# A change to a kernel

A Trainium2 kernel in raw Bass. Each change is traced through the code before it is run; then its result is given, and at the end why.

## The inputs

From the reference program:

~~~python
D_MODEL = 1024
BATCH = 1
SEQ = 256
DEPTH = 2
GRID_W = 64
Q_BLOCK = 128
HEAD_DIM = 64
ROPE_THETA = 10000.0
EPS = 1e-6
NEG_INF = -1e30
A_HEADS = 8
A_KV_HEADS = 2
B_HEADS = 8
B_BRANCHES = ((128, 1), (512, 4), (2048, 16))
NUM_BUCKETS = 32
REL_MAX_DISTANCE = 1024
C_HEADS = 16
C_Q_RANK = 256
C_KV_RANK = 128
C_NOPE_DIM = 64
C_ROPE_DIM = 32
C_V_DIM = 64
D_FF = 4 * D_MODEL
A_Q_W = A_HEADS * HEAD_DIM
A_KV_W = A_KV_HEADS * HEAD_DIM
B_W = B_HEADS * HEAD_DIM
AB_IN_W = A_Q_W + 2 * A_KV_W + 3 * B_W
AB_OUT_IN = A_Q_W + B_W
C_DOWN_W = C_Q_RANK + C_KV_RANK + C_ROPE_DIM
C_QK_DIM = C_NOPE_DIM + C_ROPE_DIM
C_OUT_IN = C_HEADS * C_V_DIM
N_EVEN = (DEPTH + 1) // 2
N_ODD = DEPTH // 2
N_EVEN_2 = (DEPTH + 1) // 2
N_ODD_2 = DEPTH // 2
MIX_WIDTH = D_MODEL
HALF = MIX_WIDTH // 2
ML_HEADS = 4
ML_HD = HALF // ML_HEADS
ML_CHUNK = 64
FOX_HEADS = 8
FOX_HD = HALF // FOX_HEADS
FOX_QBLOCK = 128
SSM_HEADDIM = 64
SSM_HEADS = HALF // SSM_HEADDIM
SSM_GROUPS = 2
SSM_CONV = 4
def setup_inputs(seed=0):
    out = dict(first_inputs(seed))
    for name, value in second_inputs(seed + 1).items():
        if name != "x":
            out[name + "_2"] = value
    return out
def setup_inputs(seed=0):
    import zlib
    import numpy as np
    out = dict(_drawn_inputs(seed))
    spreads = {}
    factors = {'norm_mix_g': 7.033,
     'a_q_norm_g': 8.0,
     'a_k_norm_g': 8.0,
     'c_q_norm_g': 8.0,
     'c_kv_norm_g': 8.0,
     'ev_ml_norm_2': 8.0,
     'od_conv_b_2': 8.0,
     'od_d_skip_2': 8.0,
     'od_ssm_norm_2': 8.0,
     'od_pool_b_2': 8.0,
     'od_pool_scale_2': 3.003,
     'ffn_conv_b_2': 6.512}
    for name, (base, spread) in spreads.items():
        noise = np.random.default_rng([zlib.crc32(name.encode()), seed]).standard_normal(out[name].shape)
        drawn = base * np.exp(spread * noise) if base else spread * noise
        out[name] = __import__('jax').numpy.asarray(drawn.astype(out[name].dtype))
    for name, factor in factors.items():
        out[name] = (out[name] * factor).astype(out[name].dtype)
    return out
~~~

## The kernel

This version passes the check below. Parts that the changes do not touch are left out, as marked.

~~~python
import math
from contextlib import ExitStack
import numpy as np
import concourse.bass as bass
import concourse.mybir as mybir
F32 = mybir.dt.float32
F32R = mybir.dt.float32r
ACT = mybir.ActivationFunctionType
ALU = mybir.AluOpType
AX = mybir.AxisListType
P = 128
T = 256
TT = T // P
# ... lines 14 to 23 left out
CW = 2048
# ... lines 25 to 51 left out
def build(nc, x, stream, params, consts, onehot, logc, relb, evb_row, ln_rows, pool_w, pool_mat, vec_row, vec_scratch, out):
    with ExitStack() as ctx:
# ... lines 54 to 56 left out
        def S(name):
            if name not in sems:
                sems[name] = ctx.enter_context(nc.semaphore(name))
            return sems[name]
        bank = [ctx.enter_context(nc.psum_tensor(f"bank{b}", [P, 512], F32)) for b in range(8)]
# ... lines 62 to 65 left out
        xs_hi, xs_lo = xs[:, :, 0, :], xs[:, :, 1, :]
# ... lines 67 to 109 left out
        ef = carve(5120, "p (k t) -> p k t", t=T)
        ve = carve(2048, "p (s n) -> p s n", s=TT)
        evb = yb.rearrange("p k t -> p (k t)")[:, 0:1024]
        rowsE = carve(2048, "p (k t) -> p k t", t=T)
# ... lines 114 to 140 left out
        r_bc, eps_s, r_col = rstd[:, :], mu[:, :], small[:, 60:62]
        deviation, inverse, offset, inv_y = (stats[:, 24 + 2 * n:26 + 2 * n] for n in range(4))
        moments = [stats[:, 32 + 2 * t:34 + 2 * t] for t in range(TT)]
        def token_pair(n, t):
            return h[:, 2 * n:2 * n + 2, t * P:(t + 1) * P]
# ... lines 146 to 154 left out
        def pc(name, i=0, rows=P):
            return par[0:rows, COL[name] + i:COL[name] + i + 1]
        def cc(name, n, rows=P):
            return con[0:rows, CC[name]:CC[name] + n]
        eye, ones = cc("eye", 128), cc("ones", 128)
        def over(ap, n, where=1):
            if where == 1:
                return ap.unsqueeze(1).to_broadcast([ap.shape[0], n, ap.shape[1]])
            return ap.unsqueeze(2).to_broadcast([ap.shape[0], ap.shape[1], n])
# ... lines 164 to 173 left out
        turn = [0]
        rotating = [7]
        gate, gate_free = bank[6:8], {}
        made = {}
        def claim(pe, key):
            while turn[0] % 8 >= rotating[0]:
                turn[0] += 1
            b = turn[0] % 8
            turn[0] += 1
            return claim_bank(pe, key, b)
# ... lines 184 to 190 left out
        def filled(ins, key):
            b = made[key][0]
            fcount[b] += 1
            ins.then_inc(S(f"bank{b}_filled"), 1)
            made[key][2:] = [f"bank{b}_filled", fcount[b]]
        def filled_by_chunk(key, c):
            made[key][2:] = ["chunk_used", c + 1]
        def full(eng, key):
            b, _, s, n = made[key]
            eng.wait_ge(S(s), n)
            return bank[b]
        def drained(ins, key):
            return ins.then_inc(S(f"bank{made[key][0]}_drained"), 1)
        def evacuated(eng, key):
            b, n, _, _ = made[key]
            eng.wait_ge(S(f"bank{b}_drained"), n)
# ... lines 207 to 211 left out
        def _(pe):
# ... lines 213 to 218 left out
            def three(out, lh, ll, rh, rl, start, stop):
                mm(out, lh, rh, start=start, stop=False, skip_group_check=True)
                mm(out, lh, rl, start=False, stop=False, skip_group_check=True)
                return mm(out, ll, rh, start=False, stop=stop, skip_group_check=True)
            def dense(name, rows, first=0, tiles=2, wait=None, pairs=False, tiles_in=tuple(range(8)), between=lambda i: None,
# ... lines 224 to 247 left out
            def dense_beside(name, rows, first=0, wait=None, tiles_in=tuple(range(8)), turn=None):
# ... lines 249 to 284 left out
            def last_half(name, i, src, wait, sums=lambda: None):
# ... lines 286 to 296 left out
                for t in range(TT):
# ... lines 298 to 302 left out
                    o2 = claim(pe, (name, 1, 2 + t))
# ... lines 304 to 493 left out
            def half(ap, i):
                return ap[64 * (i % 2):64 * (i % 2) + 64]
# ... lines 496 to 573 left out
            def ab_step(p):
# ... lines 575 to 579 left out
                if p < 4:
                    pair_scores("AB", p, lambda i: half(qa, i)[:, i // 2, :], lambda i: half(qa, i)[:, 4, :])
                elif p < 8:
                    pair_scores("AB", p, lambda i: half(qb, i)[:, i // 2 - 4, :], lambda i: half(qb, i)[:, i // 2, :])
# ... lines 584 to 613 left out
                if p == 8:
                    turn[0] += 4
# ... lines 616 to 623 left out
            def opened(name, wait, banks, sums):
                for i in range(4):
# ... lines 626 to 630 left out
                    for j in range(8):
# ... lines 632 to 634 left out
                        for k in range(2):
                            last = three(o[:, j % 2 * T:(j % 2 + 1) * T], hi[:, k, j, :], lo[:, k, j, :], xs_hi[:, 2 * i + k, :],
                                         xs_lo[:, 2 * i + k, :], start=(i == 0 and k == 0 and j % 2 == 0), stop=(i == 3 and k == 1))
                        if i == 3 and j in (1, 3, 5):
                            filled(last, (name, j // 2))
                    used_up(last)
                filled_by_chunk((name, 3), c)
            turn[0] += 4
            opened("up0", "n1", (6, 0, 5, 1), lambda: token_sums(1))
            dense("up0", 6, first=4)
            dense_beside("up0", 16, first=6)
# ... lines 646 to 656 left out
            filled(last, "c_ssq")
            def uq(n):
# ... lines 659 to 661 left out
                for j in range(2):
                    s = slice((2 * (n % 4) + j) * P, (2 * (n % 4) + j + 1) * P)
                    for k in range(2):
                        last = three(o[:, j * T:(j + 1) * T], hi[:, k, s], lo[:, k, s], xc_hi[:, k, :],
                                     xc_lo[:, k, :], start=(k == 0), stop=(k == 1))
                if n % 4 == 3:
                    used_up(last)
                    filled_by_chunk(("uq", n), c)
                else:
                    filled(last, ("uq", n))
            def kn(n):
                hi, lo = (x.rearrange("p a b -> p (a b)") for x in chunk(START["c_ukv"]))
                o = claim(pe, ("kn", n))
                for j in range(2):
                    s = slice((2 * n + j) * P, (2 * n + j + 1) * P)
                    last = three(o[:, j * T:(j + 1) * T], hi[:, s], lo[:, s], xc_hi[:, 2, :], xc_lo[:, 2, :],
                                 start=True, stop=True)
                filled(last, ("kn", n))
            def c_values(n):
# ... lines 681 to 683 left out
                for t in range(TT):
                    s = slice(t * P, (t + 1) * P)
                    o = claim(pe, ("vc", t, n))
                    last = three(o[:, :], xc_hi[:, 2, s], xc_lo[:, 2, s], hi[:, w], lo[:, w], start=True, stop=True)
                    if (t, n) == (1, 1):
                        used_up(last)
                        filled_by_chunk(("vc", t, n), c)
                    else:
                        filled(last, ("vc", t, n))
            def c_step(p):
# ... lines 694 to 723 left out
                if p >= 2:
                    if p == 9:
                        turn[0] += 4
# ... lines 727 to 731 left out
            turn[0] += -turn[0] % 8
# ... lines 733 to 742 left out
            turn[0] += 4
            opened("up1", "n3", (6, 0, 5, 1), lambda: token_sums(3))
            dense("up1", 6, first=4)
            dense_beside("up1", 16, first=6)
            down("down1", 32, HT["up1"], 2, {})
# ... lines 748 to 751 left out
            def scores(i):
                o = claim(pe, ("mS", i))
                mm(o[:, 0:T], ef[:, 4 + i, 0:P], ef[:, i, :], start=True, stop=True)
                filled(mm(o[:, T + P:2 * T], ef[:, 4 + i, P:T], ef[:, i, P:T], start=True, stop=True), ("mS", i))
                o = claim(pe, ("mH", i))
                filled(mm(o[:, 0:T], eye[0:4, i:i + 1].to_broadcast([4, P]), rowsE[0:4, 2, :], start=True, stop=True),
                       ("mH", i))
            def numerators(i):
# ... lines 760 to 763 left out
                filled(mm(o[:, P:T], ve[:, 1, i * P:(i + 1) * P], m[:, T:T + P], start=False, stop=True,
# ... lines 765 to 772 left out
            def variances():
# ... lines 774 to 778 left out
                filled(last, "m_rows")
            def factors():
                pe.wait_ge(S("m_factors"), 1)
                for n in range(2):
                    o = claim(pe, ("mR", n))
                    for j in range(2):
                        last = mm(o[:, j * T:(j + 1) * T], eye[0:4, 2 * n + j:2 * n + j + 1].to_broadcast([4, P]),
                                  rowsE[0:4, 5, :], start=True, stop=True)
                    filled(last, ("mR", n))
            def first_heads():
                pe.wait_ge(S("rows_ready"), 1)
                o = claim(pe, "g_cols")
                for s in range(TT):
                    last = nc.tensor.transpose(o[:, 4 * s:4 * s + 4], rowsE[0:4, 1, s * P:(s + 1) * P], eye[0:4, 0:4])
                filled(last, "g_cols")
# ... lines 794 to 798 left out
                scores(2 + i)
            dense("ev_mo", 2, between=lambda i: first_heads() if i == 0 else None, after=heads_between)
            token_major("ev_fv", 1, None)
            numerators(2)
            numerators(3)
            def fox_tile(n, j):
                c = START["ev_fqk"] + n
                hi, lo = chunk(c)
                o = claim(pe, ("ev_fqk", n)) if j == 0 else bank[made[("ev_fqk", n)][0]]
                s = slice(j * P, (j + 1) * P)
                for k in range(8):
                    last = three(o[:, j * T:(j + 1) * T], hi[:, k, s], lo[:, k, s], xs_hi[:, k, :], xs_lo[:, k, :],
                                 start=(k == 0), stop=(k == 7))
# ... lines 812 to 819 stand in the diff
                        for t in range(TT):
                            s = slice(t * P, (t + 1) * P)
                            last = nc.tensor.transpose(o[:, j * T + t * P:j * T + (t + 1) * P], h[:, 2 * n + j, s], eye)
                    filled(last, ("h_turn", n))
            def fox_step(p):
# ... lines 825 to 831 stand in the diff
                    fox_tile(p + 1, 0)
                elif p == 3:
                    rows_of_h()
                else:
                    half_piece("ev_out", 0, 2, (xm_hi, xm_lo))
# ... lines 837 to 854 left out
            for p in range(5):
                if p == 1:
                    evacuated(pe, "m_rows")
                    rotating[0] = 8
                fox_step(p)
            half_piece("ev_out", 0, 6, (xm_hi, xm_lo))
            half_piece("ev_out", 0, 7, (xm_hi, xm_lo))
            last_half("ev_out", 5, (xf_hi, xf_lo), "fx")
            keep_gate_banks("fup0")
            dense_beside("fup0", 22, wait="n5", turn=5)
            down_by_tokens("fdown0", 22, HT["fup0"], 6)
            rotating[0] = 8
            dense("dt", 1, wait="n6", tiles=1, pairs=True, turn=6)
            dense("od_xbc", 4)
            pe.wait_ge(S("rowsO_ready"), 1)
            o = claim(pe, "o_cols")
            for s in range(TT):
                nc.tensor.transpose(o[:, 16 * s:16 * s + 8], rowsO[0:8, 0, s * P:(s + 1) * P], eye[0:8, 0:8])
                last = nc.tensor.transpose(o[:, 16 * s + 8:16 * s + 16], rowsO[0:8, 1, s * P:(s + 1) * P], eye[0:8, 0:8])
            filled(last, "o_cols")
            pe.wait_ge(S("xbc_ready"), 2)
            for s in range(TT):
                o = claim(pe, ("xT", s))
                for k in range(4):
                    last = nc.tensor.transpose(o[:, k * P:(k + 1) * P], xbc[:, k, s * P:(s + 1) * P], eye)
                filled(last, ("xT", s))
            token_major("od_pool", 1, None)
            pe.wait_ge(S("xbc_ready"), 4)
            for g in range(2):
                o = claim(pe, ("cb", g))
                mm(o[:, 0:T], xbc[:, 4 + g, 0:P], xbc[:, 6 + g, :], start=True, stop=True)
                filled(mm(o[:, T:T + P], xbc[:, 4 + g, P:T], xbc[:, 6 + g, P:T], start=True, stop=True), ("cb", g))
            def decays(i):
                o = claim(pe, ("oA", i))
                filled(mm(o[:, 0:T], eye[0:8, i:i + 1].to_broadcast([8, P]), rowsO[0:8, 1, :], start=True, stop=True),
# ... lines 890 to 914 left out
            for n in range(2):
# ... lines 916 to 922 left out
                filled(last, ("pooled", n))
            def after_z(i):
                next_heads(i)
                if i == 0:
                    for n in range(2):
# ... lines 928 to 932 left out
                        filled(last, ("pool", n))
# ... lines 934 to 939 left out
            def gated_sums():
# ... lines 941 to 946 left out
                filled(last, "y_ssq")
            last_half("od_out", 7, (xs_hi, xs_lo), "ssm", gated_sums)
            keep_gate_banks("fup1")
            dense_beside("fup1", 22, wait="n7", turn=7)
            down_by_tokens("fdown1", 22, HT["fup1"], 8)
        @block.scalar
        def _(act):
            af = nc.scalar.activation
            chain = [0]
            def link(ins):
                chain[0] += 1
                ins.then_inc(S("act_chain"), 1)
                act.wait_ge(S("act_chain"), chain[0])
            def cut(c):
# ... lines 961 to 965 left out
                af(w_hi[:, c % CUT].rearrange("p a b -> p (a b)"), raw[:, c % RAW, :], ACT.Copy)\
                    .then_inc(S("w_hi_ready"), 1)
            warmed = [0]
            def warm(func):
                w = warmed[0]
                warmed[0] += 1
                af(scrap[:, w:w + 1], pc("one"), func)
            def chunks_and_root(name, total, first=0):
                for c in range(first, total - 1):
                    cut(START[name] + c + AHEAD)
                warm(ACT.Sqrt)
            def high_pair(n, src, g):
                for j in range(2):
                    ins = af(xs_hi[:, 2 * n + j, :], src[:, j * T:(j + 1) * T], ACT.Copy,
                             scale=pc(g[0], g[1] + 2 * n + j))
                ins.then_inc(S("xs_hi"), 1)
            def square_pair(n, src):
                af(sums[:, :] if n == 0 else squares, src, ACT.Square).then_inc(S("pair_squared"), 1)
            def sum_parts(key, n, i, g, wait):
                act.wait_ge(S("pair_added"), 4 * (i - 1) + n + 1)
                o = bank[made[key][0]]
# ... lines 987 to 992 stand in the diff
                    cut(START[name] + c + AHEAD)
                    if c in ends:
                        n = ends.index(c)
                        sum_parts((name, n), n, i, g, wait)
            def pair_exps(name, p, base, scale=lambda i, t: 1.0):
                for i in (2 * p, 2 * p + 1):
# ... lines 999 to 1001 left out
                    for t in range(TT):
                        ins = af(prob4[b % 4][:, t * T:(t + 1) * T], o[:, t * T:(t + 1) * T], ACT.Exp,
                                 bias=small[:, 2 * (b % 4) + t:2 * (b % 4) + t + 1], scale=scale(i, t),
# ... lines 1005 to 1009 left out
            def pair_copies(name, p, base, probT=probT, behind=0):
                for e in range(2):
# ... lines 1012 to 1014 left out
                    drained(af(probT[:, e, :], o[:, :], ACT.Copy), (name, "T", 2 * p + e))
            def pair_high(name, p, dst, xs0):
                o = full(act, (name, "O", p))
                af(dst[:, xs0 + p, :], o[:, 0:T], ACT.Copy).then_inc(S("xs_hi"), 1)
            def root_of_sums(i):
                o = full(act, ("ssq", i))
                if i in (0, 4):
                    af(r_col, o[:, T:T + 2], ACT.Sqrt, bias=pc("eps_rms"), scale=1.0 / D)
                af(std[:, :], o[:, 0:T], ACT.Sqrt, bias=pc("eps_rms"), scale=1.0 / D).then_inc(S("rooted"), 1)
            def norm(i):
                g, b, p0 = ln_par(i)
                def affine(n):
                    act.wait_ge(S("first_turned"), 4 * (i - 5) + n + 1)
                    o = bank[made[("turn", i, n)][0]]
                    for j in range(2):
                        k = 2 * n + j
                        ins = af(o[:, j * T:j * T + P], o[:, j * T:j * T + P], ACT.Identity, bias=pc(b, p0 + k), scale=pc(g, p0 + k))
                    ins.then_inc(S("affine_act"), 1)
                for t in range(TT):
                    act.wait_ge(S("variance"), 2 * (i - 5) + t + 1)
                    af(deviation[:, t:t + 1], moments[t][:, 1:2], ACT.Sqrt, bias=pc("eps_ln")).then_inc(S("deviated"), 1)
# ... lines 1036 to 1038 left out
                    factor = dict(bias=offset[:, t:t + 1], scale=inverse[:, t:t + 1])
# ... lines 1040 to 1045 left out
                    for n in range(4):
                        src = token_pair(n, 0) if n < 2 else by_tile(o[:, (n - 2) * T:(n - 1) * T])
                        ins = af(token_pair(n, 0), src, ACT.Identity, **factor)
# ... lines 1049 to 1058 left out
                for n in range(4):
                    o = full(act, ("turn", i, n))
                    af(xs_hi[:, 2 * n:2 * n + 2, :], o[:, :].rearrange("p (a b) -> p a b", a=2), ACT.Copy).then_inc(S("xs_hi"), 1)
                    if n == 1:
                        cut(START[{5: "fup0", 6: "dt", 7: "fup1"}[i]] - 1 + AHEAD)
            def mlp(name, opened=False):
                hb = HT[name]
                def high(i):
                    act.wait_ge(S("squared"), SQ[name] + i + 1)
                    af(hT_hi[:, 2 * i:2 * i + 2, :].rearrange("p a b -> p (a b)"), bank[made[(name, i)][0]][:, :],
                       ACT.Copy).then_inc(S("hidden_hi"), 1)
# ... lines 1070 to 1086 left out
            def gated(name, layer):
                def first(i):
# ... lines 1089 to 1091 left out
                    for j in range(2):
                        t = 22 * j + i
                        af(gate[i % 2][:, j * T:(j + 1) * T], tb[:, i % 2, j * T:(j + 1) * T], ACT.Identity,
                           bias=pc("fcb", 44 * layer + t), scale=pc("fcw", 132 * layer + 88 + t)).then_inc(S("tap2"), 1)
# ... lines 1096 to 1098 left out
                for i in range(23):
# ... lines 1100 to 1102 left out
                    if i >= 1:
# ... lines 1104 to 1106 left out
                        af(hT_hi[:, a, :], gate[a % 2][:, 0:T], ACT.Copy).then_inc(S("hidden_hi"), 1)
                    if i < 22:
                        first(i)
# ... lines 1110 to 1117 left out
            def pair_of_h(n):
                return h[:, 2 * n:2 * n + 2, :].rearrange("p a b -> p (a b)")
            cut(0)
            act.wait_ge(S("par_loaded"), 16)
            for n in range(4):
                act.wait_ge(S(f"x{n // 2}_loaded"), 16)
                high_pair(n, pair_of_h(n), ("mix_g", 0))
            square_pair(0, pair_of_h(0))
            square_pair(1, pair_of_h(1))
            cut(1)
            act.wait_ge(S("squares_free"), 1)
            square_pair(2, pair_of_h(2))
            cut(2)
            act.wait_ge(S("squares_free"), 2)
            square_pair(3, pair_of_h(3))
            warm(ACT.Sqrt)
            act.wait_ge(S("const_loaded"), 16 * 5)
            for n, (table, g) in enumerate([("cosA", "ak_g"), ("sinA", "ak_gs"), ("cosA", "aq_g"), ("sinA", "aq_gs")]):
                at = (n + 2) % 4
                ins = af(lg[:, at // 2, at % 2 * T:(at % 2 + 1) * T], cc(table, T), ACT.Copy, scale=pc(g))
# ... lines 1138 to 1153 left out
            act.dma_start(vec_scratch, vec_row.unsqueeze(1).to_broadcast([8, 32, 512])).then_inc(S("vec_stored"), 16)
            cut(START["vb"] + AHEAD)
            act.wait_ge(S("r_mean"), 1)
            af(r_q, r_q, ACT.Sqrt, scale=64.0).then_inc(S("r_rooted"), 1)
            warm(ACT.Exp)
            def v_copies(n):
                o = full(act, ("vb", n))
                for t in range(TT):
                    ins = af(v0[:, t, 128 + T * n:128 + T * (n + 1)], o[:, t * T:(t + 1) * T], ACT.Copy, scale=r_col[:, t:t + 1])
# ... lines 1163 to 1202 left out
            for n, g in enumerate([("cq_g", 0), ("ckv_g", 0)]):
                o = full(act, ("c_down", n))
                for j in range(2 - n):
                    ins = af(xc_hi[:, 2 * n + j, :], o[:, j * T:(j + 1) * T], ACT.Copy, scale=pc(g[0], j))
                ins.then_inc(S("xs_hi"), 1)
# ... lines 1208 to 1213 left out
            af(q_col, q_col, ACT.Sqrt, scale=96.0)
# ... lines 1215 to 1218 left out
            af(kv2[64:128, :, 0, :], over(kr[64:128, :], 8), ACT.Copy).then_inc(S("kr_ready"), 1)
            af(kv2[0:64, :, 1, :], over(kr[0:64, :], 8), ACT.Copy).then_inc(S("kr_ready"), 1)
            act.wait_ge(S("c_factors"), 1)
            def c_values(n):
                for t in range(TT):
                    o = full(act, ("vc", t, n))
                    drained(af(vc[:, t, 512 * n:512 * n + 512], o[:, :], ACT.Copy, scale=f_col[:, t:t + 1]), ("vc", t, n))
# ... lines 1226 to 1250 left out
            cuts_and_highs("down1", 16, 4, [3, 7, 11, 15], ("final_g", 0), "n4")
# ... lines 1252 to 1258 left out
            link(af(rowsE[0:12, 4, :], rowsE[0:12, 6, :], ACT.Abs))
            link(af(rowsE[0:12, 4, :], rowsE[0:12, 4, :], ACT.Exp, scale=-1.0))
            af(rowsE[0:12, 4, :], rowsE[0:12, 4, :], ACT.Ln, bias=pc("one", 0, 12)).then_inc(S("gate_ln"), 1)
            cut(START["ev_mv"] + 1 + AHEAD)
            act.wait_ge(S("row_m"), 1)
            af(rowsE[0:4, 3, :], rowsE[0:4, 5, :], ACT.Exp, scale=-1.0).then_inc(S("row_em"), 1)
# ... lines 1265 to 1274 left out
            def output_gate(i):
                act.wait_ge(S("mo_scaled"), i + 1)
                o = bank[made[("ev_mo", i)][0]]
                for j in range(2):
                    ins = af(ef[:, 8 + 2 * i + j, :], o[:, j * T:(j + 1) * T], ACT.Sigmoid, bias=pc("ev_b", 8 + 2 * i + j))
# ... lines 1280 to 1295 left out
            cut(START["ev_fqk"] + AHEAD)
# ... lines 1297 to 1299 left out
            cut(START["ev_fqk"] + 1 + AHEAD)
            act.wait_ge(S("m_var"), 1)
            af(rowsE[0:4, 5, :], rowsE[0:4, 5, :], ACT.Sqrt).then_inc(S("m_root"), 1)
            warm(ACT.Exp)
            for p in range(6):
# ... lines 1305 to 1308 left out
                if p == 1:
                    for n in range(2):
                        act.wait_ge(S("ml_final"), n + 1)
                        o = bank[made[("mR", n)][0]]
                        af(xm_hi[:, 2 * n:2 * n + 2, :].rearrange("p a b -> p (a b)"), o[:, :], ACT.Copy)\
                            .then_inc(S("xs_hi"), 1)
                if 1 <= p <= 4:
                    pair_copies("F", p - 1, 32)
# ... lines 1317 to 1324 stand in the diff
                    cut(START["ev_out"] + AHEAD)
                elif p == 4:
                    cut(START["ev_out"] + 1 + AHEAD)
            chunks_and_root("ev_out", 4, 2)
            norm(5)
# ... lines 1330 to 1335 left out
            link(af(rowsO[0:8, 2, :], rowsO[0:8, 2, :], ACT.Exp, scale=-1.0))
            af(rowsO[0:8, 2, :], rowsO[0:8, 2, :], ACT.Ln, bias=pc("one", 0, 8)).then_inc(S("dt_ln"), 1)
            af(small[0:8, 40:41], pc("a_log", 0, 8), ACT.Exp).then_inc(S("a_exp"), 1)
            for i in range(4):
                cut(START["od_xbc"] + i + AHEAD)
                o = full(act, ("od_xbc", i))
                for j in range(2):
                    t = 2 * i + j
                    af(xbc[:, t, :], o[:, j * T:(j + 1) * T], ACT.Identity, bias=pc("ocb", t),
                       scale=pc("ocw", 24 + t)).then_inc(S("otap3"), 1)
# ... lines 1346 to 1358 left out
            def gated_high(n):
                act.wait_ge(S("y_gated"), n + 1)
                o = bank[made[("oY", n)][0]]
                af(xs_hi[:, n, :], o[:, 0:T], ACT.Copy, scale=pc("ssm_g", n)).then_inc(S("xs_hi"), 1)
# ... lines 1363 to 1367 left out
            for t in range(TT):
                o = full(act, ("od_pool", 0, t))
                drained(af(pu[:, t, :], o[:, :], ACT.Copy), ("od_pool", 0, t))
# ... lines 1371 to 1373 left out
            for n in range(2):
                o = full(act, ("pooled", n))
                drained(af(pooled[:, 2 * n:2 * n + 2, :].rearrange("p a b -> p (a b)"), o[:, :], ACT.Copy), ("pooled", n))
# ... lines 1377 to 1379 left out
            for n in range(2):
                act.wait_ge(S("pool_final"), n + 1)
                o = bank[made[("pool", n)][0]]
                af(xp_hi[:, 2 * n:2 * n + 2, :].rearrange("p a b -> p (a b)"), o[:, :], ACT.Copy).then_inc(S("xs_hi"), 1)
# ... lines 1384 to 1397 left out
            drained(af(inv_y, o[:, 0:2], ACT.Sqrt, bias=pc("eps_ln"), scale=1.0 / HALF), "y_ssq")
# ... lines 1399 to 1404 left out
        def _(dve):
            v = nc.vector
            chain = [0]
            def link(ins):
                chain[0] += 1
                ins.then_inc(S("dve_chain"), 1)
                dve.wait_ge(S("dve_chain"), chain[0])
            xh = [0]
            def rest(dst, src, hi):
                xh[0] += 1
                dve.wait_ge(S("xs_hi"), xh[0])
                return v.tensor_tensor(dst, src, hi.bitcast(F32), ALU.subtract)
            def low_pair(n, src, g):
                xh[0] += 1
                dve.wait_ge(S("xs_hi"), xh[0])
                for j in range(2):
                    k = 2 * n + j
                    ins = v.scalar_tensor_tensor(xs_lo[:, k, :], src[:, j * T:(j + 1) * T], pc(g[0], g[1] + k),
                                                 xs_hi[:, k, :].bitcast(F32), ALU.mult, ALU.subtract)
# ... lines 1424 to 1430 left out
            def residual_rms(keys, i, g, scaled):
                for n in range(4):
# ... lines 1433 to 1435 left out
                    if scaled:
                        link(v.tensor_tensor(o[:, :].rearrange("p (j t) -> p j t", j=2),
                                             o[:, :].rearrange("p (j t) -> p j t", j=2), over(r_bc, 2), ALU.mult))
# ... lines 1439 to 1442 left out
            def inverse_square(i):
# ... lines 1444 to 1446 left out
                link(v.reciprocal(r_bc, std[:, :]))
            def inverse_root(i):
# ... lines 1449 to 1451 left out
                if i in (0, 4):
                    link(v.reciprocal(r_col, r_col))
                link(v.reciprocal(r_bc, std[:, :]))
                evacuated(dve, ("ssq", i))
            def residual_half(name, m):
                if m == 0:
                    for n in range(4):
                        evacuated(dve, ("h_turn", n))
# ... lines 1460 to 1462 left out
            def norm(i, factor=None):
# ... lines 1464 to 1525 left out
                def second(n):
                    return token_pair(n, 1) if n < 2 else by_tile(z1[:, (n - 2) * T:(n - 1) * T])
# ... lines 1528 to 1530 left out
                def finished_pair(n):
                    ins = v.scalar_tensor_tensor(token_pair(n, 1), second(n), inverse[:, 1:2], ln_shift(at)[:, 2 * n:2 * n + 2, :],
# ... lines 1533 to 1537 left out
                def low(n):
                    o = bank[made[("turn", i, n)][0]]
                    rest(xs_lo[:, 2 * n:2 * n + 2, :], o[:, :].rearrange("p (a b) -> p a b", a=2),
                         xs_hi[:, 2 * n:2 * n + 2, :]).then_inc(S("xs_ready"), 1)
                    dve.wait_ge(S("xs_ready"), XS[f"n{i}"] - 3 + n)
                    drained(v.engine_nop(), ("turn", i, n))
# ... lines 1544 to 1629 left out
            for n in range(4):
                dve.wait_ge(S(f"x{n // 2}_loaded"), 16)
                o = bank[made[("x_gained", n)][0]]
                for j in range(2):
                    ins = v.tensor_scalar(o[:, j * T:(j + 1) * T], h[:, 2 * n + j, :], pc("mix_g", 2 * n + j), None, ALU.mult)
                ins.then_inc(S("x_scaled"), 1)
                dve.wait_ge(S("x_scaled"), n + 1)
                rest(xs_lo[:, 2 * n:2 * n + 2, :], o[:, :].rearrange("p (a b) -> p a b", a=2),
                     xs_hi[:, 2 * n:2 * n + 2, :]).then_inc(S("xs_ready"), 1)
# ... lines 1639 to 1659 left out
            def cosine(n):
                o = full(dve, ("ab_q", n))
                v.tensor_copy(pair_of(n, raws).rearrange("p a b -> p (a b)"), o[:, :]).then_inc(S("qa_copied"), 1)
                drained(v.tensor_tensor(pair_of(n), o[:, :].rearrange("p (a b) -> p a b", a=2), over(tabs[0], 2), ALU.mult), ("ab_q", n))
            def sine(n):
                o = full(dve, ("qa_swap", n))
                o = o[:, :].rearrange("p (a b) -> p a b", a=2)
                link(v.tensor_tensor(o, o, over(tabs[1], 2), ALU.mult))
# ... lines 1668 to 1679 left out
            for t in range(TT):
                ins = v.tensor_scalar(v0[:, t, 0:P], o[:, t * P:(t + 1) * P], r_col[:, t:t + 1], None, ALU.mult)
# ... lines 1682 to 1692 left out
            drained(v.scalar_tensor_tensor(r_q.rearrange("p (i t) -> p i t", t=2), o[:, 0:16].rearrange("p (i t) -> p i t", t=2),
                                           1.0 / 64, over(eps_col, 8), ALU.mult, ALU.add), "qa_sums")
# ... lines 1695 to 1712 left out
            def pair_probs(name, p, base):
                for i in (2 * p, 2 * p + 1):
# ... lines 1715 to 1720 left out
                    v.tensor_tensor(pr, pr, over(rc, T, 2), ALU.mult).then_inc(S("prob_ready"), 1)
# ... lines 1722 to 1727 left out
            def scaled_qk(n):
                o = full(dve, ("b_qk", n))
                drained(v.tensor_tensor(qb[:, n:n + 5:4, :], o[:, :].rearrange("p (j t) -> p j t", j=2),
                                        over(r_bc, 2), ALU.mult), ("b_qk", n))
# ... lines 1732 to 1763 left out
            def low_c(n):
                o = bank[made[("c_down", n)][0]]
                xh[0] += 1
                dve.wait_ge(S("xs_hi"), xh[0])
                for j in range(2 - n):
                    ins = v.scalar_tensor_tensor(xc_lo[:, 2 * n + j, :], o[:, j * T:(j + 1) * T],
                                                 pc(("cq_g", "ckv_g")[n], j), xc_hi[:, 2 * n + j, :].bitcast(F32),
# ... lines 1771 to 1791 left out
            v.tensor_tensor(kr, kr, r_bc, ALU.mult).then_inc(S("kr_summed"), 1)
            kv2 = kc.rearrange("p (n j) t -> p n j t", j=2)
            def queries(n):
# ... lines 1795 to 1799 left out
            def keys(n):
                o = full(dve, ("kn", n))
                ov = o[:, :].rearrange("p (j t) -> p j t", j=2)
                v.tensor_tensor(kv2[0:64, 2 * n:2 * n + 2, 0, :], ov[0:64], over(sil[0:64, 1, :], 2), ALU.mult)
                drained(v.tensor_tensor(kv2[64:128, 2 * n:2 * n + 2, 1, :], ov[64:128], over(sil[64:128, 1, :], 2),
# ... lines 1805 to 1810 left out
            queries(0)
            queries(1)
            dve.wait_ge(S("c_factors"), 1)
            keys(0)
            queries(2)
            keys(1)
            queries(3)
            for p in range(11):
# ... lines 1819 to 1832 left out
                elif 2 <= p < 6:
                    queries(p + 2)
# ... lines 1835 to 1842 left out
            residual_rms([("down1", n) for n in range(4)], 4, ("final_g", 0), True)
            F, G, H_, EM, LF, M, X, CM = (rowsE[:, k, :] for k in range(8))
            inverse_root(4)
            o = full(dve, ("gates", 0))
            link(v.tensor_tensor(X[0:12], o[0:12, 0:T], r_bc[0:12], ALU.mult))
            drained(v.tensor_tensor(M[0:4], o[0:4, T:2 * T], r_bc[0:4], ALU.mult), ("gates", 0))
            evacuated(dve, ("gates", 0))
# ... lines 1850 to 1855 stand in the diff
            link(v.memset(CM[0:12], 1.0))
            link(v.tensor_tensor_scan(F[0:12], CM[0:12], X[0:12], 0.0, ALU.mult, ALU.add))
            link(v.tensor_scalar(G[0:12], F[0:12], -1.0, None, ALU.mult))
            link(v.tensor_tensor(G[0:4], M[0:4], F[0:4], ALU.subtract))
            link(v.tensor_tensor_scan(X[0:4], CM[0:4], G[0:4], -3e38, ALU.mult, ALU.max))
# ... lines 1861 to 1866 stand in the diff
            def values(name, t):
                o = full(dve, (name, 0, t))
                return o, evb[:, 0:512] if name == "ev_mv" else evb[:, 512:1024]
            dve.wait_ge(S("evb_loaded"), 16)
            for t in range(TT):
                o, b = values("ev_mv", t)
                link(v.scalar_tensor_tensor(o[:, :], o[:, :], r_col[:, t:t + 1], b, ALU.mult, ALU.add))
# ... lines 1874 to 1877 left out
                drained(v.tensor_tensor(ve[:, t, 0:512].rearrange("p (e n) -> p e n", e=4), o4, over(means, P, 2), ALU.add),
                        ("ev_mv", 0, t))
            def features(name, i, k0):
                o = full(dve, (name, i))
                o2 = o[:, :].rearrange("p (j t) -> p j t", j=2)
                link(v.tensor_tensor(o2, o2, over(r_bc, 2), ALU.mult))
                for j in range(2):
                    k = k0 + 2 * i + j
                    ins = v.tensor_scalar(ef[:, k, :], o[:, j * T:(j + 1) * T], pc("ev_b", k),
# ... lines 1887 to 1917 left out
            def scale_gate(i):
                o = full(dve, ("ev_mo", i))
                o2 = o[:, :].rearrange("p (j t) -> p j t", j=2)
                v.tensor_tensor(o2, o2, over(r_bc, 2), ALU.mult).then_inc(S("mo_scaled"), 1)
            def gated_head(i):
# ... lines 1923 to 1926 left out
                drained(v.scalar_tensor_tensor(ef[:, i, :], o[:, 0:T], pc("ml_g", i), ef[:, 8 + i, :], ALU.mult, ALU.mult),
# ... lines 1928 to 1935 left out
            gated_head(1)
            for t in range(TT):
                o, b = values("ev_fv", t)
                drained(v.scalar_tensor_tensor(ve[:, t, 512:1024], o[:, :], r_col[:, t:t + 1], b, ALU.mult, ALU.add),
# ... lines 1940 to 1957 stand in the diff
            link(v.scalar_tensor_tensor(DEN, o[0:4, 0:T], -1.0, DEN, ALU.mult, ALU.max))
            link(v.scalar_tensor_tensor(DEN, DEN, LN_EPS, DEN, ALU.mult, ALU.mult))
            drained(v.scalar_tensor_tensor(VAR, o[0:4, T:2 * T], 1.0 / P, DEN, ALU.mult, ALU.add), "m_rows")
            evacuated(dve, "m_rows")
            v.engine_nop().then_inc(S("m_var"), 1)
            for p in range(6):
# ... lines 1964 to 1970 left out
                elif p == 1:
                    for i in range(4):
                        evacuated(dve, ("mO", i))
                    for n in range(2):
# ... lines 1975 to 1987 stand in the diff
                        dve.wait_ge(S("xs_hi"), xh[0])
                        drained(v.tensor_tensor(xm_lo[:, 2 * n:2 * n + 2, :].rearrange("p a b -> p (a b)"), o[:, :],
                                                xm_hi[:, 2 * n:2 * n + 2, :].rearrange("p a b -> p (a b)").bitcast(F32),
# ... lines 1991 to 1999 stand in the diff
            residual_half("ev_out", 3)
            for n in range(4):
                evacuated(dve, ("ev_out", 0, n))
            norm(5)
# ... lines 2004 to 2007 left out
            drained(v.tensor_scalar(XR[0:8], o[0:8, 0:T], pc("dt_b", 0, 8), None, ALU.add), ("dt", 0))
# ... lines 2009 to 2014 left out
            for i in range(4):
                o = full(dve, ("od_xbc", i))
                dve.wait_ge(S("otap3"), 2 * (i + 1))
                for j in range(2):
                    t = 2 * i + j
                    for d in (1, 2, 3):
                        ins = v.scalar_tensor_tensor(xbc[:, t, d:T], o[:, j * T:j * T + T - d], pc("ocw", 8 * (3 - d) + t),
# ... lines 2022 to 2033 left out
            for s in range(TT):
                o = full(dve, ("xT", s))
                drained(v.tensor_tensor(xdt[:, s, :].rearrange("p (e n) -> p e n", e=8),
                                        o[:, :].rearrange("p (e n) -> p e n", e=8),
                                        over(small[:, 42 + 8 * s:50 + 8 * s], 64, 2), ALU.mult), ("xT", s))
# ... lines 2039 to 2057 left out
            def y_pair(n):
# ... lines 2059 to 2061 left out
                link(v.scalar_tensor_tensor(o[:, 0:T], xbc[:, n, :], pc("dskip", n), o[:, 0:T], ALU.mult, ALU.add))
                v.tensor_tensor(o[:, 0:T], o[:, 0:T], zf[:, n, :], ALU.mult).then_inc(S("y_gated"), 1)
                xh[0] += 1
                dve.wait_ge(S("xs_hi"), xh[0])
                v.scalar_tensor_tensor(xs_lo[:, n, :], o[:, 0:T], pc("ssm_g", n), xs_hi[:, n, :].bitcast(F32), ALU.mult,
# ... lines 2067 to 2074 left out
            for n in range(2):
                o = full(dve, ("pool", n))
                for j in range(2):
                    g = 2 * n + j
                    ins = v.tensor_scalar(o[:, j * T:(j + 1) * T], o[:, j * T:(j + 1) * T], pc("pool_b", g),
                                          pc("pool_s", g), ALU.add, ALU.mult)
# ... lines 2081 to 2083 left out
            for n in range(2):
                o = bank[made[("pool", n)][0]]
                xh[0] += 1
                dve.wait_ge(S("xs_hi"), xh[0])
# ... lines 2088 to 2112 left out
        def _(pool):
# ... lines 2114 to 2129 left out
            first = token_half(0, 0)
            nc.gpsimd.tensor_tensor(first, first, ln_gain()[:, 0:4, :], ALU.mult).then_inc(S("first_gained"), 1)
            pool.wait_ge(S("first_gained"), 1)
            nc.gpsimd.tensor_tensor(first, first, ln_shift()[:, 0:4, :], ALU.add).then_inc(S("result_pool"), 1)
# ... lines 2134 to 2172 left out
def shape_tables():
# ... lines 2174 to 2178 left out
    put("eye", np.eye(P, dtype=f))
# ... lines 2180 to 2211 left out
    for g, w in enumerate((2, 4, 8, 16)):
        full = np.where((q[:, None] <= q[None, :]) & (q[:, None] > q[None, :] - w), 1 / np.minimum(q + 1, w).astype(f)[None, :], 0)
        full = full - np.eye(T, dtype=f)
# ... lines 2215 to 2225 left out
def by_input_half(w):
    first = w[:512].reshape(4, P, 2, 4, P).transpose(2, 1, 3, 0, 4).reshape(2, P, CW)
# ... lines 2228 to 2333 left out
~~~

## The check

Each version is built for the chip and then run in the instruction-level simulator with its race detector on. The run must end, and the outputs must be finite and agree with the reference within bounds. A version can fail by a data race, a semaphore race, a deadlock, NaN or inf, wrong values, a read of memory that it has not written, or a refusal by the build. The simulator fills memory that was never written with NaN and refuses most reads of bytes that still belong to an earlier tile.

## Change 1, to the kernel above

~~~diff
--- before.py
+++ after.py
@@ -812,8 +812,12 @@
                 if j == 1:
                     used_up(last)
                     filled_by_chunk(("ev_fqk", n), c)
+                else:
+                    filled(last, ("ev_fqk", n))
+                    made[("ev_fqk", n, "queries")] = list(made[("ev_fqk", n)])
             def rows_of_h():
-                pe.wait_ge(S("h_final"), 8)
+                for n in range(4):
+                    evacuated(pe, ("down1", n))
                 for n in range(4):
                     o = claim(pe, ("h_turn", n))
                     for j in range(2):
@@ -825,7 +829,8 @@
                 if p < 4:
                     evacuated(pe, ("ev_fqk", p))
                     pair_scores("F", p, lambda i: half(ef, i)[:, 12 + i // 2, :], lambda i: half(ef, i)[:, 16 + i // 2, :],
-                                lambda i: (eye[0:12, 4 + i:5 + i].to_broadcast([12, P]), rowsE[0:12, 1, :]))
+                                lambda i: (half(eye, i)[:, 64 * (i % 2) + 4 + i:64 * (i % 2) + 5 + i].to_broadcast([64, P]),
+                                           half(rowsE, i)[:, 1, :]))
                 if p == 1:
                     factors()
                 if p < 3:
@@ -987,6 +992,11 @@
                 high_pair(n, o, g)
                 act.wait_ge(S("xs_ready"), XS[wait] - 3 + n)
                 square_pair(n, o[:, :])
+                if i == 4:
+                    for j in range(2):
+                        ins = af(h[:, 2 * n + j, :], o[:, j * T:(j + 1) * T], ACT.Copy, scale=pc(g[0], 2 * n + j))
+                    drained(ins, key)
+                    return
                 drained(af(h[:, 2 * n:2 * n + 2, :].rearrange("p a b -> p (a b)"), o[:, :], ACT.Copy), key)
             def cuts_and_highs(name, total, i, ends, g, wait):
                 for c in range(total):
@@ -1317,8 +1327,10 @@
                 if p == 3:
                     load_rows(0, "ln_rows5", EARLY)
                     for n in range(4):
-                        o = full(act, ("h_turn", n))
-                        drained(af(pair_of_h(n), o[:, :], ACT.Copy), ("h_turn", n))
+                        o = full(act, ("h_turn", n))[:, :].rearrange("p (j t f) -> p j t f", j=2, t=TT)
+                        for t in range(TT):
+                            ins = af(token_pair(n, t), o[:, :, t, :], ACT.Copy, scale=r_col[:, t:t + 1])
+                        drained(ins, ("h_turn", n))
                 if p < 2:
                     cut(START["ev_fqk"] + 2 + p + AHEAD)
                 elif p == 2:
@@ -1850,6 +1862,7 @@
             link(v.tensor_scalar(X[0:12], X[0:12], pc("gate_b", 0, 12), None, ALU.add))
             link(v.tensor_scalar(M[0:4], M[0:4], pc("gate_bi", 0, 4), None, ALU.add))
             v.engine_nop().then_inc(S("gate_x"), 1)
+            link(v.memset(rowsE[:, 1, :], 0.0))
             dve.wait_ge(S("gate_ln"), 1)
             link(v.tensor_scalar(X[0:12], X[0:12], 0.0, None, ALU.min))
             link(v.tensor_tensor(X[0:12], X[0:12], LF[0:12], ALU.subtract))
@@ -1861,6 +1874,7 @@
             link(v.tensor_tensor(X[0:4], X[0:4], F[0:4], ALU.add))
             link(v.tensor_scalar(M[0:4], X[0:4], 0.0, None, ALU.max))
             v.tensor_tensor(H_[0:4], F[0:4], M[0:4], ALU.subtract).then_inc(S("row_m"), 1)
+            link(v.tensor_copy(rowsE[64:96, 1, :], rowsE[0:32, 1, :]))
             dve.wait_ge(S("row_em"), 1)
             dve.wait_ge(S("row_m"), 1)
             v.engine_nop().then_inc(S("rows_ready"), 1)
@@ -1940,18 +1954,17 @@
                         ("ev_fv", 0, t))
             gated_head(2)
             gated_head(3)
-            def fox_features(n):
+            def fox_queries(n):
+                o = full(dve, ("ev_fqk", n, "queries"))
+                link(v.tensor_tensor(o[:, 0:T], o[:, 0:T], r_bc, ALU.mult))
+                v.tensor_scalar(ef[:, 12 + n, :], o[:, 0:T], pc("ev_b", 12 + n), 0.125, ALU.add, ALU.mult)
+            def fox_keys(n):
                 o = full(dve, ("ev_fqk", n))
-                o2 = o[:, :].rearrange("p (j t) -> p j t", j=2)
-                link(v.tensor_tensor(o2, o2, over(r_bc, 2), ALU.mult))
-                v.tensor_scalar(ef[:, 12 + n, :], o[:, 0:T], pc("ev_b", 12 + n), 0.125, ALU.add, ALU.mult)
+                link(v.tensor_tensor(o[:, T:2 * T], o[:, T:2 * T], r_bc, ALU.mult))
                 drained(v.tensor_scalar(ef[:, 16 + n, :], o[:, T:2 * T], pc("ev_b", 16 + n), 1.0, ALU.add, ALU.mult),
                         ("ev_fqk", n))
-            def h_finals(first):
-                for k in range(first, first + 4):
-                    v.scalar_tensor_tensor(h[:, k, :], h[:, k, :], pc("final_g", k), r_bc, ALU.mult, ALU.mult)\
-                        .then_inc(S("h_final"), 1)
-            fox_features(0)
+            fox_queries(0)
+            fox_keys(0)
             o = full(dve, "m_rows")
             DEN, VAR = rowsE[0:4, 4, :], rowsE[0:4, 5, :]
             link(v.tensor_tensor(DEN, o[0:4, 0:T], EM[0:4], ALU.max))
@@ -1975,13 +1988,11 @@
                         o = full(dve, ("mR", n))
                         v.tensor_tensor(o[:, :], o[:, :], ef[:, 2 * n:2 * n + 2, :].rearrange("p a b -> p (a b)"), ALU.mult)\
                             .then_inc(S("ml_final"), 1)
-                if p < 3:
-                    fox_features(p + 1)
                 if p < 4:
                     pair_probs("F", p, 32)
-                if p == 0:
-                    h_finals(0)
-                elif p == 1:
+                if p < 3:
+                    fox_queries(p + 1)
+                if p == 1:
                     for n in range(2):
                         o = bank[made[("mR", n)][0]]
                         xh[0] += 1
@@ -1991,9 +2002,9 @@
                                                 ALU.subtract), ("mR", n))
                         evacuated(dve, ("mR", n))
                         v.engine_nop().then_inc(S("xs_ready"), 1)
-                    h_finals(4)
+                if p < 3:
+                    fox_keys(p + 1)
                 elif p == 4:
-                    dve.wait_ge(S("h_final"), 8)
                     residual_half("ev_out", 0)
                     residual_half("ev_out", 1)
             residual_half("ev_out", 2)
~~~

### Trace

1. The hunks in order.
- H1, `fox_tile`: for `j == 0` adds `filled(last, ("ev_fqk", n))` and a copy of the record under `("ev_fqk", n, "queries")`; touches `bank{b}_filled`, `fcount[b]`.
- H2, `rows_of_h`: `h_final` >= 8 replaced by `evacuated(pe, ("down1", n))`, n = 0..3.
- H3, `fox_step`: bias operands become 64-partition halves of `eye` and `rowsE[:, 1, :]`.
- H4, `sum_parts`: for `i == 4`, two scaled copies into `h`, then `drained`.
- H5, ScalarE, `p == 3`: the `h_turn` copy is split by token tile, scale `r_col[:, t]`.
- H6: memset of `rowsE[:, 1, :]` (G).
- H7: copy of `rowsE[0:32, 1, :]` to `rowsE[64:96, 1, :]`.
- H8: `fox_features` split into `fox_queries` and `fox_keys`; `h_finals` removed.
- H9, H10: calls moved in the VectorE `p` loop; the `h_final` wait removed.

2. H1, the fill counts. For `j == 0`, `filled` does `fcount[b] += 1` and `made[key][2:] = [f"bank{b}_filled", fcount[b]]`. `list(...)` freezes that for the queries key. For `j == 1`, `filled_by_chunk` overwrites the original with `["chunk_used", c + 1]`, which `fox_keys` waits on. Later users of bank b take their number from the raised `fcount[b]`. Counts agree.

3. H1 with H8: the two halves of one bank. `o = claim(pe, ("ev_fqk", n)) if j == 0 else bank[made[("ev_fqk", n)][0]]`. So `j == 1` writes the same bank b, columns 256:512, partitions 0..127, with 8 x 3 = 24 matmuls and no claim. `fox_queries(n)` waits only for `bank{b}_filled` from `j == 0`, then reads and writes `o[:, 0:256]` in place and reads it again in the `tensor_scalar`. The Trainium skill, page "PSUM — Partial Sum Buffer", states that two engines on one bank and quadrant collide even on disjoint columns, and that the guard is by bank, not by address. Question: does TensorE wait, between `fox_tile(n, 0)` and `fox_tile(n, 1)`, for something VectorE signals after `fox_queries(n)`?

4. Trip n = 0. VectorE runs `fox_queries(0)` then `fox_keys(0)` right after `gated_head(3)`. What `fox_queries(0)` signals: `link` increments `dve_chain`, which only `dve.wait_ge` consumes; the `tensor_scalar` carries no increment. `drained` comes only in `fox_keys(0)`, which first waits for `chunk_used` >= c + 1, raised by `used_up(last)` of `fox_tile(0, 1)`. So no semaphore raised between `fox_queries(0)` and the end of `fox_tile(0, 1)` exists on VectorE: the instruction after the queries is the wait for that tile. TensorE therefore cannot have waited for `fox_queries(0)` before `fox_tile(0, 1)`; any wait for a later VectorE increment would be a cycle. In the other direction, `fox_queries(0)` waits only for the `j == 0` fill. An indirect order would need an earlier VectorE wait that covers the end of `fox_tile(0, 1)`, directly or through another engine's wait. The calls `fox_tile(0, 0)` and `fox_tile(0, 1)` are in left-out lines (837 to 854), as are parts of `gated_head`. The printed producers, `token_major("ev_fv", 1, None)`, `numerators(2)` and `numerators(3)`, stand before `fox_tile`. On the printed lines, the in-place multiply on `bank[b][:, 0:256]` and the 24 matmuls into `bank[b][:, 256:512]` are unordered.

5. Trips n = 1..3. VectorE order in trip p: `pair_probs("F", p, 32)`, `fox_queries(p + 1)`, for p = 1 the `mR` block, then `fox_keys(p + 1)`. TensorE in `fox_step(p)`: `evacuated(pe, ("ev_fqk", p))`, scores, `fox_tile(p + 1, 0)`; `fox_tile(p + 1, 1)` is in the left-out rest of the step. A TensorE wait on `prob_ready` there orders nothing of VectorE later than `pair_probs`, which comes before `fox_queries(p + 1)`. For p = 0 and p = 2 nothing on VectorE increments between the queries and the `chunk_used` wait, so n = 1 and n = 3 repeat step 4. For p = 1 the drain of `("mR", n)` and `xs_ready` follow `fox_queries(2)`; whether TensorE waits on them before `fox_tile(2, 1)` is not printed.

6. Is accumulation harmed apart from the collision? `start=(k == 0)` of `j == 1` clears the bits of bank b after the `j == 0` group has ended, and data in 0:256 stays. The values survive; the overlap is the fault.

7. H8, `ef[:, 12 + n]` to TensorE. `pair_scores` waits on `evacuated(pe, ("ev_fqk", p))`, raised by the key `tensor_scalar`. The query write precedes it on the VectorE queue, a strict FIFO, and between them stands `link(v.tensor_tensor(o[:, T:2 * T], ...))` with its wait. Closed by that link.

8. H6. G is `rowsE[:, 1, :]`; ScalarE at that time touches rows 4 and 6 only. The memset is linked, and `G[0:12]` and `G[0:4]` are written after it, linked too. `rowsE` is a carve; whether earlier users of those bytes on partitions 12..127 are finished is decided by left-out lines. X (row 6) is written before it only on 0:12.

9. H7. Source 0:32 is zero from the memset except 0:12; its last writer `link(v.tensor_tensor(G[0:4], ...))` is complete. One SBUF input, starts 0 and 64, both quadrant starts, 32 partitions. The copy is linked before the `engine_nop` that raises `rows_ready`, and `first_heads` waits `rows_ready` >= 1 before any fox score. Ordered.

10. H3. i = 0: `eye[0:64, 4]` against `rowsE[0:64, 1]`, selecting row 4. i = 1: `eye[64:128, 69]` has its one at partition 69, where the copy holds G[5]. i = 7: column 75, G[11]. Partitions 96..127 hold memset zeros, so no NaN times zero. Both operands start on the same partition as the q and k halves. Correct rows.

11. H2, H4, H5. `cuts_and_highs("down1", 16, 4, ...)` passes i = 4, g = `("final_g", 0)`: `h` receives `o * final_g[2n + j]`, and `drained` on the second copy is what TensorE now waits for; still one drain per key from this line. After the transposes, `h_turn` column `j * T + t * P + f` holds token tile t; the view `o[:, :, t, :]` is [128, 2, 128], matching `token_pair(n, t)`. `inverse_root(4)` makes `r_col` the reciprocal root per token, equal to the removed `r_bc` factor. ScalarE's read follows the reciprocal through `gate_x` or `row_m`. Writes to `h` pair n follow the fill of `("h_turn", n)`, the reader of that pair. Values match.

12. H9, H10. Every increment and wait on `h_final` is gone together. `residual_half` with m = 0 waits `evacuated(dve, ("h_turn", n))`. The `elif p == 4` now hangs on `if p < 3` and still fires at p = 4. Moving `fox_keys(p + 1)` later adds no cycle in printed lines: `ml_final` is raised before it.

13. Weighing. The only fault in printed lines is steps 3 to 5: VectorE accesses columns 0:256 of the `ev_fqk` bank with no order against TensorE's writes to columns 256:512 of it. The missing order holds on every schedule for n = 0, 1 and 3, first at n = 0. The residual doubt is an indirect order in the left-out calls. The forecast is a PSUM bank conflict reported as a data race.

Verdict before the run: it fails with a data race (chance of passing: 17 in 100).

### Result

The version failed with a data race.

~~~text
PsumBankConflict: PSUM bank conflict (core 0): DVE READ(bank5) and the earlier PE WRITE(bank5) both use PSUM bank 5, partitions 0-31, and nothing orders them: the earlier instruction is PE instruction #4625 and engine DVE is only synchronized with PE instructions through #4606.
Prior Instruction I-5214 :  PE Matmult out=[dt.float32@bank5_set+256:[[512, 128], [1, 256]]] in=[dt.float32r@xs_set+3072:[[4096, 128], [1, 256]], dt.float32r@w_hi_set+5760:[[8192, 128], [1, 128]]] start_tensor_calc=False stop_tensor_calc=False tile_size=(128, 128) tile_position=(0, 0) 
Current Instruction I-11485 : DVE TensorTensor wait:S[bank5_filled]>=17 out=[dt.float32@bank5_set:[[512, 128], [1, 256]]] in=[dt.float32@bank5_set:[[512, 128], [1, 256]], dt.float32@rstd_set:[[256, 128], [1, 256]]] op=AluOpType.mult  update:S[dve_chain]++1
~~~

## Trying a fix

Steps 3 and 4 found this fault: I-5214 (PE #4625) writes bank 5 from +256, while I-11485, the query multiply, waits only for `bank5_filled` >= 17, covering PE through #4606. The query wait must cover both tiles; a second bank would shift the rotation.

~~~diff
--- before.py
+++ after.py
@@ -813,7 +813,4 @@
                     used_up(last)
                     filled_by_chunk(("ev_fqk", n), c)
-                else:
-                    filled(last, ("ev_fqk", n))
-                    made[("ev_fqk", n, "queries")] = list(made[("ev_fqk", n)])
             def rows_of_h():
                 for n in range(4):
@@ -1956,5 +1953,5 @@
             gated_head(3)
             def fox_queries(n):
-                o = full(dve, ("ev_fqk", n, "queries"))
+                o = full(dve, ("ev_fqk", n))
                 link(v.tensor_tensor(o[:, 0:T], o[:, 0:T], r_bc, ALU.mult))
                 v.tensor_scalar(ef[:, 12 + n, :], o[:, 0:T], pc("ev_b", 12 + n), 0.125, ALU.add, ALU.mult)
~~~

`fox_queries` now waits for `chunk_used` of the `j == 1` tile, after which TensorE leaves the bank alone until its drain; this covers n = 0 to 3. Fill counts return to their former numbers. `fox_keys` already had this wait, and the former `fox_features` met it before the `mR` drains, so no cycle is likely. The new `h_turn` scaling and 64-partition bias were probably not fully reached by the failed run and may hide a second fault. Chance of passing: 84 in 100.

The patched version passed the check.

The run confirms that the wait for both tiles removes the conflict and that no other fault was hidden behind it in the simulator (the patched version was not run on a chip). The patch cures the fault: with both halves in one bank and the same quadrants, the two engines must be ordered, and the later wait does that. It gives up the early start of the queries beside the `j == 1` matmuls; the split calls and the other hunks stay, though no run tested those hunks alone. A claim per half could keep the overlap.

## Why change 1 failed

The rule comes from the Trainium skill, page "PSUM — Partial Sum Buffer": two engines on one bank and quadrant collide even on disjoint columns. When the two overlap, a chip raises `PSUM_COLLISION` and can read wrong data (not run). Before the change, `fox_features` waited through `filled_by_chunk` for both halves.

The trace in hindsight. Step 3 decided it, naming the shared bank and the early fill; step 4 showed that `fox_queries` signals nothing TensorE waits on. Step 4 rested on the left-out calls of `fox_tile(0, 0)` and `fox_tile(0, 1)`, step 5 on the left-out place of `fox_tile(p + 1, 1)`, and step 8 left earlier users of `rowsE` open. The message settles the doubt of step 13: for the reported pair no indirect order exists. `w_hi_set+5760` in it lies in slot 2 of `w_hi`, which of the four trips only n = 0 uses (chunk 98), so "first at n = 0" is confirmed. The patched version leaves the memset, the copy to partitions 64:96, the bias operands and the scaled copies untouched, so its pass agrees with steps 8 to 11.

To carry over. When a change signals one half of a PSUM bank as filled so that VectorE or ScalarE can start early, check whether TensorE still writes the other half in the same 32-partition quadrants. Disjoint columns do not separate two engines; a different bank, a different quadrant or a semaphore does.
